# A change to a kernel

A Trainium2 kernel in raw Bass. Each change is traced through the code before it is run; then its result is given, and at the end why.

## The inputs

From the reference program:

~~~python
D_MODEL = 1024
BATCH = 1
SEQ = 512
DEPTH = 1
DEC_BATCH = 8
DEC_SEQ = 1
PAST_LEN = 4096
PAGE_SIZE = 128
PLE_DIM = 256
N_HEADS = 16
QK_NOPE = 64
QK_ROPE = 32
V_HEAD = 64
Q_LORA = 384
KV_LORA = 256
ROPE_THETA = 10000.0
ATTN_SCALE = (QK_NOPE + QK_ROPE) ** -0.5
Q_BLOCK = 128
C_CONV = 512
CONV_WIDTH = 31
CONV_STATE = CONV_WIDTH - 1
N_GROUPS = 4
EXPERTS_PER_GROUP = 8
N_EXPERTS = N_GROUPS * EXPERTS_PER_GROUP
TOP_K = 2
D_EXPERT = 256
MOE_BLOCK = 128
DN_ALPHA = (2 * DEPTH) ** 0.25
DN_BETA = (8 * DEPTH) ** -0.25
LN_EPS = 1e-5
RMS_EPS = 1e-6
NEG_INF = -1e30
OFF_KV = Q_LORA
OFF_KR = OFF_KV + KV_LORA
OFF_CONV = OFF_KR + QK_ROPE
OFF_GA = OFF_CONV + 2 * C_CONV
OFF_GB = OFF_GA + D_MODEL
D_IN = OFF_GB + D_MODEL
IN_OFFSETS = (OFF_KV, OFF_KR, OFF_CONV, OFF_GA, OFF_GB)
kernel_name = "hybrid_conv_mla_hiermoe_deepnorm_step"
~~~

The reference program's inputs, by name, type and shape:

~~~text
x_prompt: float32 [1, 512, 1024]
x_sample: float32 [8, 1, 1024]
cache_ckv: float32 [1, 320, 128, 256]
cache_krope: float32 [1, 320, 128, 32]
state_conv: float32 [1, 8, 30, 512]
page_table: int32 [8, 32]
p_prompt: float32 [1, 1, 512, 256]
p_sample: float32 [1, 8, 1, 256]
w_in: float32 [1, 1024, 3744]
q_norm_g: float32 [1, 384]
w_uq: float32 [1, 384, 1536]
kv_norm_g: float32 [1, 256]
w_uk: float32 [1, 256, 16, 64]
w_uv: float32 [1, 256, 16, 64]
w_o_attn: float32 [1, 1024, 1024]
w_dw: float32 [1, 31, 512]
b_dw: float32 [1, 512]
conv_ln_g: float32 [1, 512]
conv_ln_b: float32 [1, 512]
w_pw2: float32 [1, 512, 1024]
w_out: float32 [1, 1024, 1024]
ln1_g: float32 [1, 1024]
ln1_b: float32 [1, 1024]
w_group: float32 [1, 1024, 4]
w_router: float32 [1, 1024, 32]
w_gate: float32 [1, 32, 1024, 256]
w_up: float32 [1, 32, 1024, 256]
w_down: float32 [1, 32, 256, 1024]
ln2_g: float32 [1, 1024]
ln2_b: float32 [1, 1024]
w_ple_gate: float32 [1, 1024, 1024]
w_ple_proj: float32 [1, 256, 1024]
ple_norm_g: float32 [1, 1024]
~~~

## The kernel

This version passes the check below. Parts that the changes do not touch are left out, as marked.

~~~python
from contextlib import ExitStack
import numpy as np
import concourse.bass as bass
from concourse import mybir
F32 = mybir.dt.float32
I32 = mybir.dt.int32
U32 = mybir.dt.uint32
ALU = mybir.AluOpType
ACT = mybir.ActivationFunctionType
AX = mybir.AxisListType
P = 128
D = 1024
NPR = 512
NS = 8
T = NPR + NS
TH = T // 2
KD = D // P
QL, KVL, ROPE, NOPE, VH = 384, 256, 32, 64, 64
KQ, KKV = QL // P, KVL // P
KR = (KVL + ROPE) // 3
HEADS = 16
PAIRS = HEADS // 2
CC = 512
KC = CC // P
CW = 31
NA = KKV + 1 + KQ + 2 * KC
B_CKV, B_KR, B_CQ, B_CA, B_CB = 0, KKV, KKV + 1, KKV + 1 + KQ, KKV + 1 + KQ + KC
PAIRW = 2 * KQ * P + 2 * KKV * P + 2 * KVL
PAGE, NPAGES = 128, 32
NPOOL = 5 * NS * NPAGES // 4
NEXP, NGRP, EPG, DE = 32, 4, 8, 256
CAP = 64
EPAIRS = NEXP // 2
OVB = 2 * T // CAP
SLOTS = (NEXP + OVB) * CAP
EW = KD * 2 * DE + 2 * D
TILES = 5
ROWS = [P, P, P, P, NS]
N_NRM, LN_STEPS, RND, FD = 10, 10, 13, 8
CONV_STEPS = KC * CW
N_INI = 6
R_EXP, R_EXP2, R_RANK, R_SLOT, R_STEPS = 12, 19, 29, 51, 57
H_X2, H_PLE, H_STEPS, HA_STEPS = 10, 11, 14, 6
SCALE = float((NOPE + ROPE) ** -0.5)
ALPHA = float(2.0 ** 0.25)
LN_EPS, RMS_EPS = 1e-5, 1e-6
BIG = 3.0e38
NEG = -1e30
CI, C1, CU, CM = 0, 128, 256, 384
CTHR = CM + 512
CGID = CTHR + 8
CEID = CGID + 32
CEB = CEID + 32
CM8 = CEB + 32
CTOK = CM8 + 16
CVAL = CTOK + 5
CBLK = CVAL + 5
CSEL = CBLK + 16
NCON = CSEL + 32
VQG, VKG, VBD, VLG, VLB, VDW = 0, 3, 5, 9, 13, 17
NVEC = VDW + KC * CW
A_MIX = 0
A_OT = 4160
A_XT = 8320
A_HT = 12480
A_SIGB = A_HT + B_CA * T
A_EXT = A_HT + NA * T
A_EXS = A_EXT + KC * (CW - 1 + NPR)
A_ACC = A_EXS + KC * NS * CW
A_TMP = A_ACC + KC * T + 80
A_PAIR = A_TMP + 3 * T + 8
A_QT = A_PAIR + 2 * PAIRW
A_KT = A_QT + 4 * T
A_V = A_KT + 4 * NPR
A_P = A_V + 2 * NPR
A_PT = A_P + 2 * 1280
A_KRING = A_PT + 2 * 2048
A_RQ = A_KRING + 2 * 3072
A_SML = A_RQ + T
A_END1 = A_SML + 2053
A_RC = A_PT + 80
A_RS = A_RC + T
A_ERING = A_PAIR
A_SG = A_ERING + 2 * 20 * P
A_S = A_SG + T
A_WUV = A_S + 4104
A_PC = A_WUV + 2048
A_PTS = A_PC + 512
A_OLAT = A_PTS + 512
A_OLT = A_OLAT + 256
A_WO = A_OLT + 512
A_WBIG = A_EXT
A_RT = A_WBIG + 8192
A_X1 = A_RT + 2048
A_LN = A_X1 + TILES * D
A_RW = A_LN + 2048
A_X1T = A_RW + 288
A_W0 = A_X1T + 1024
A_W1 = A_OT
A_XG = A_MIX
A_XGT = A_XG + 2048
A_HS = A_XGT + 1024
A_HTS = A_HS + 512
assert A_HTS + 256 <= A_OT
A_Y = A_W1 + 2 * EW
A_PLT = A_Y + 2048
assert A_PLT + 2 * T <= A_EXT
A_ROWS = A_LN
A_WPP = A_W1
A_PG = A_X1T
A_F = A_W0
ARENA = max(A_END1, A_W0 + 2 * EW)
def decoder_layer(nc, a, o):
    ctx = ExitStack()
    with ctx:
        def sb(name, shape, dt=F32):
            return ctx.enter_context(nc.sbuf_tensor(name, shape, dt))
        def sem(name):
            return ctx.enter_context(nc.semaphore(name))
        arena = sb("arena", [P, ARENA])
        ps = ctx.enter_context(nc.psum_tensor("ps", [P, 8, 512], F32))
        def at(off, n):
            return arena[:, off:off + n]
# ... lines 124 to 126 left out
        eps = sb("eps", [P, 2])
        ident, ones, utri, maskw = con[:, CI:CI + P], con[:, C1:C1 + P], con[:, CU:CU + P], con[:, CM:CM + 512]
# ... lines 129 to 141 left out
        def take(n):
            small[0] += n
            return at(small[0] - n, n)
# ... lines 145 to 157 left out
        POFF = [0, 128, 384, 768]
# ... lines 159 to 162 left out
        def sqc(c):
            return at(A_S + c * T, T)
# ... lines 165 to 171 left out
        S = at(A_S, 4104)
# ... lines 173 to 188 left out
        wpp = at(A_WPP, 2 * D).rearrange("p (k n) -> p k n", k=2)
        x1 = at(A_X1, TILES * D).rearrange("p (t n) -> p t n", t=TILES)
        lnr = at(A_LN, 2 * D).rearrange("p (t n) -> p t n", t=2)
        rw = at(A_RW, KD * 36).rearrange("p (k n) -> p k n", k=KD)
        x1T = at(A_X1T, KD * P).rearrange("p (k n) -> p k n", k=KD)
        plT = at(A_PLT, 2 * T).rearrange("p (k t) -> p k t", k=2)
        bst = sb("bst", [P, 2, 6])
        mv = sb("mv", [P, 2])
        rstd = sb("rstd", [P, 2])
        rt = [A_RT]
        def route(n, dt=F32):
            rt[0] += n
            v = at(rt[0] - n, n)
            return v if dt == F32 else v.bitcast(dt)
        def by_tile(n, dt=F32):
            return route(TILES * n, dt).rearrange("p (t n) -> p t n", t=TILES)
        L = by_tile(40)
        gv, gi, ev, ei = by_tile(8), by_tile(8, U32), by_tile(8), by_tile(8, U32)
        gf = route(TILES)
# ... lines 208 to 214 left out
        gates = sb("gates", [P, 2, TILES])
# ... lines 216 to 222 left out
        wx = [at(A_W0, 2 * EW).rearrange("p (x n) -> p x n", x=2), at(A_W1, 2 * EW).rearrange("p (x n) -> p x n", x=2)]
        xg = at(A_XG, 2 * D).rearrange("p (s n) -> p s n", s=2)
        xgT = at(A_XGT, KD * P).rearrange("p (k n) -> p k n", k=KD)
        sgE = at(A_HS, 256)
        hs = at(A_HS + 256, 256)
        htT = at(A_HTS, 256).rearrange("p (c n) -> p c n", c=2)
        yb = at(A_Y, 2 * D).rearrange("p (s n) -> p s n", s=2)
        ln2r = at(A_ROWS, 2 * D).rearrange("p (t n) -> p t n", t=2)
        pgr = at(A_PG, D)
        fb = at(A_F, 10 * D).rearrange("p (s n) -> p s n", s=10)
        fbT = at(A_F + 9 * D, D).rearrange("p (k n) -> p k n", k=KD)
        zeros = at(A_MIX, D)
        x1d = nc.dram_tensor("x1_scratch", (T, D), F32, kind="Internal").ap()
        ybd = nc.dram_tensor("y_scratch", (SLOTS, D), F32, kind="Internal").ap()
        tokd = nc.dram_tensor("token_of_slot", (SLOTS, 1), F32, kind="Internal").ap()
        s_con = sem("s_con")
        s_x = sem("s_x")
        s_w1 = [sem("s_w1a"), sem("s_w1b")]
        s_ini = sem("s_ini")
# ... lines 242 to 307 left out
        s_yz = sem("s_yz")
        s_tk = sem("s_tk")
        s_tl = sem("s_tl")
        s_out = sem("s_out")
        s_wx = [[sem("s_w00"), sem("s_w01")], [sem("s_w10"), sem("s_w11")]]
        s_plw = sem("s_plw")
        s_plg = sem("s_plg")
        s_gt = [[sem("s_gt00"), sem("s_gt01")], [sem("s_gt10"), sem("s_gt11")]]
        s_h = sem("s_h")
        s_hd = sem("s_hd")
        s_hsc = sem("s_hsc")
        s_yo = [sem("s_yoa"), sem("s_yob")]
        s_own = sem("s_own")
        class Moe:
            def __init__(self, n):
                self.ic = sem(n + "ic")
                self.xg = [sem(n + "xga"), sem(n + "xgb")]
                self.xt = sem(n + "xt")
                self.xa = sem(n + "xa")
                self.xd = sem(n + "xd")
# ... lines 328 to 338 left out
        def kpage(s, j):
            return kring[0:KR, s, j * 3 * P:(j + 1) * 3 * P]
        def vpage(s, j):
            return kring[:, s, j * KVL:(j + 1) * KVL]
        def overflow(eng, blocks, body):
            with eng.Fori(0, OVB // 4) as i:
                for s in range(2):
                    with eng.If(blocks > 4 * i + 2 * s):
                        body(EPAIRS + 2 * i + s, s, EPAIRS // 2 + i)
        block = ctx.enter_context(nc.Block())
        @block.sync
        def _(sp):
# ... lines 351 to 384 left out
            def k_pages(r, g, s):
                sp.load(numbers, pages[0:1, bass.ds(8 * (16 * r + g), 4)])
                for j in range(4):
                    pg = sp.snap(numbers[j], min_val=0, max_val=NPOOL - 1)
                    sp.dma_start(kpage(s, j), a["kT"][bass.ds(pg, 1)].rearrange("a p n -> (a p) n")).then_inc(s_k[s], 16)
            def v_pages(r, g, s):
                sp.load(numbers, pages[0:1, bass.ds(8 * (16 * r + g), 4)])
                for j in range(4):
                    pg = sp.snap(numbers[j], min_val=0, max_val=NPOOL - 1)
                    sp.dma_start(vpage(s, j), a["vc"][bass.ds(pg, 1)].rearrange("a p n -> (a p) n")).then_inc(s_k[s], 16)
# ... lines 395 to 430 left out
            sp.wait_ge(s_mt, KD)
            sp.dma_start(x1[:, 0:4], a["x"][0:NPR].rearrange("(t p) n -> p t n", p=P)).then_inc(s_wb, 16)
            sp.dma_start(x1[0:NS, 4], a["x"][NPR:T]).then_inc(s_wb, 16)
            sp.dma_start(lnr[:], a["lnrows"][:, 0:2]).then_inc(s_wb, 16)
            for x in range(2):
# ... lines 436 to 438 left out
            for t in range(TILES):
                sp.wait_ge(s_fd, FD * (t + 1))
                sp.dma_start(x1d[t * P:t * P + ROWS[t]], x1[0:ROWS[t], t]).then_inc(s_x1, 16)
            sp.wait_ge(s_f, TILES)
            sp.dma_start(wbig[:], a["w_plg"]).then_inc(s_plg, 16)
            sp.dma_start(plT[:], a["plT"]).then_inc(s_plw, 16)
            sp.dma_start(ln2r[:], a["lnrows"][:, 2:4]).then_inc(s_plw, 16)
            sp.wait_ge(s_r, R_STEPS)
            sp.dma_start(pgr[:], a["lnrows"][:, 4]).then_inc(s_plw, 16)
            with sp.Fori(1, EPAIRS // 2) as i:
                for s in range(2):
# ... lines 450 to 455 left out
            def weights(p, s, n):
                sp.wait_ge(moe.y, p - 1)
                sp.sem_inc(s_own, 1)
                for x in range(2):
                    e = sp.value_load(ovi[0:1, bass.ds(2 * (p - EPAIRS) + x, 1)], min_val=0, max_val=NEXP - 1)
                    sp.dma_start(wx[s][:, x], a["wexp"][bass.ds(e, 1)].rearrange("a p n -> (a p) n")
                                 ).then_inc(s_wx[s][x], 16)
            overflow(sp, blocks, weights)
            sp.wait_ge(s_ovr, 1)
            sp.dma_start(wpp[:], a["w_plp"]).then_inc(s_plw, 16)
            for t in range(TILES):
                sp.wait_ge(s_hd, H_STEPS * (t + 1))
                sp.dma_start(o["y"][t * P:t * P + ROWS[t]], fb[0:ROWS[t], 6 + t % 2]).then_inc(s_yo[t % 2], 16)
            sp.wait_ge(s_yo[0], 48)
            sp.wait_ge(s_yo[1], 32)
            sp.wait_ge(s_out, 64)
        @block.tensor
        def _(pe):
            mm = nc.tensor.matmul
            tr = nc.tensor.transpose
            pe.wait_ge(s_x, 32)
            def a_block(b, s, n):
                pe.wait_ge(s_w1[s], 16 * n)
                if not (isinstance(b, int) and b < 2):
                    pe.wait_ge(s_ht, b - 1)
                for k in range(KD):
                    for h in range(2):
                        x = mm(ps[:, 2 * s + h, 0:TH], w1[:, s, k], xT[:, k, h * TH:(h + 1) * TH],
                               start=(k == 0), stop=(k == KD - 1))
                x.then_inc(s_ha, 1)
# ... lines 486 to 502 left out
            WQ, WK, WV, WL = 0, 2 * KQ * P, 2 * KQ * P + KKV * P, 2 * KQ * P + 2 * KKV * P
# ... lines 504 to 519 left out
            def gen_kv(p, s):
                pe.wait_ge(s_ga, 4 * p + 1)
                pe.wait_ge(s_gd, 6 * p + 2)
                for c in range(KKV):
                    mm(ps[:, 0, :], pw[:, s, WK + c * P:WK + (c + 1) * P], hT[:, B_CKV + c, 0:NPR],
                       start=(c == 0), stop=(c == KKV - 1))
                for j in range(4):
                    for c in range(KKV):
                        y = mm(ps[:, 1, j * P:(j + 1) * P], hT[:, B_CKV + c, j * P:(j + 1) * P],
                               pw[:, s, WV + c * P:WV + (c + 1) * P], start=(c == 0), stop=(c == KKV - 1))
                y.then_inc(s_g, 1)
            def gen_lat(p, s):
                pe.wait_ge(s_ga, 4 * p + 4)
                pe.wait_ge(s_gd, 6 * p + 5)
                for x in range(2):
                    for c in range(KKV):
                        y = mm(ps[:, 0, (2 * x + c) * NS:(2 * x + c + 1) * NS],
                               pw[0:64, s, WL + x * KVL + c * P:WL + x * KVL + (c + 1) * P],
                               qT[0:64, s, x, NPR:T], start=True, stop=True)
                y.then_inc(s_g, 1)
# ... lines 540 to 572 left out
            def values(p, s):
                pe.wait_ge(s_ta, 4 * (p + 1))
                pe.wait_ge(s_td, 4 * (p + 1))
                for j in range(4):
                    for x in range(2):
                        y = mm(ps[64 * x:64 * x + 64, 7, j * P:NPR], vv[:, s, j, 64 * x:64 * x + 64],
                               pT[:, x, j, j * P:NPR], start=(j == 0), stop=(j == 3))
                y.then_inc(s_o, 1)
# ... lines 581 to 658 left out
            def k_new(r):
                pe.wait_ge(s_ske, 1 + 17 * r + 15)
                for bb in range(4):
                    for c in range(3):
                        y = mm(ps[32 * bb:32 * bb + 32, 4, 0:1], qcur[:, c, bb], knew[:, c, bb:bb + 1],
                               start=(c == 0), stop=(c == 2))
                y.then_inc(s_sk, 1)
            def v_new(r):
                pe.wait_ge(s_rnd, RND * r + 11)
                pe.wait_ge(s_pte, 1 + 18 * r)
                tr(ps[0:NS, 6, 0:P], pnm[:, :], ident).then_inc(s_pt, 1)
                pe.wait_ge(s_pte, 1 + 18 * r + 1)
                pe.wait_ge(s_on, 1 + r)
                pe.sem_inc(s_own, 1)
                for bb in range(4):
                    y = mm(ps[32 * bb:32 * bb + 32, 7, 0:KVL], pnT[:, 32 * bb:32 * bb + 32], ckvs[:, :],
                           start=True, stop=False)
                y.then_inc(s_ov, 1)
            def v_turn(r, g):
                s = g % 2
                pe.wait_ge(s_pcx, 17 * r + g + 2)
                if g == 0:
                    pe.wait_ge(s_ske, 1 + 17 * r + 17)
                elif g >= 2:
                    pe.wait_ge(s_pte, 1 + 18 * r + g)
                for u in range(2):
                    y = tr(ps[:, 4 + s, u * P:(u + 1) * P], pc[:, s, u * P:(u + 1) * P], ident)
                y.then_inc(s_pt, 1)
# ... lines 687 to 699 left out
            def o_turn(r):
                pe.wait_ge(s_on, 1 + r + 1)
                for c in range(KKV):
                    y = tr(ps[:, 6, c * P:(c + 1) * P], olat[:, c * P:(c + 1) * P], ident)
                y.then_inc(s_pt, 1)
# ... lines 705 to 736 left out
            def b_block(j, s, n):
                pe.wait_ge(s_wo[s], 16 * n)
                if isinstance(j, int) and j < 2:
                    pe.wait_ge(s_da, 1 + 16)
                    pe.wait_ge(s_dd, 1 + 8)
                else:
                    pe.wait_ge(s_bt, j - 1)
                for k in range(KD):
                    for h in range(2):
                        y = mm(ps[:, 2 * s + h, 0:TH], wo[:, s, k], oT[:, k, h * TH:(h + 1) * TH],
                               start=(k == 0), stop=(k == KD - 1))
                y.then_inc(s_b, 1)
# ... lines 749 to 784 left out
            mm(ps[:, 7, 0:TILES * 32], ones, pf[:, 0:TILES].rearrange("p t e -> p (t e)"), start=False, stop=True)
            mm(ps[:, 7, 256:288], ones, pf[:, TILES], start=True, stop=True).then_inc(s_rp, 1)
            pe.wait_ge(s_tl, 16)
            tr(ps[:, 6, 0:SLOTS // P], tokrow[:, :], ident[0:SLOTS // P, 0:SLOTS // P]).then_inc(s_rp, 1)
            def experts(m, p, xslot, n):
                w = wx[xslot]
                pe.wait_ge(m.xg[xslot], 16 * n)
                if not (isinstance(p, int) and p == 0):
                    pe.wait_ge(m.xa, p)
                    pe.wait_ge(m.xd, p)
                for k in range(KD):
                    y = tr(ps[:, k // 4, (k % 4) * P:(k % 4 + 1) * P], xg[:, xslot, k * P:(k + 1) * P], ident)
                y.then_inc(m.xt, 1)
                pe.wait_ge(m.xa, p + 1)
                pe.wait_ge(m.xd, p + 1)
                pe.wait_ge(s_wx[xslot][0], 16 * n)
                pe.wait_ge(s_wx[xslot][1], 16 * n)
                for k in range(KD):
                    for x in range(2):
                        y = mm(ps[64 * x:64 * x + 64, 2, :], xgT[:, k, 64 * x:64 * x + 64],
                               w[:, x, k * 512:(k + 1) * 512], start=(k == 0), stop=(k == KD - 1))
                y.then_inc(m.h, 1)
                pe.wait_ge(m.hs, p + 1)
                for c in range(2):
                    y = tr(ps[:, 4, c * P:(c + 1) * P], hs[:, c * P:(c + 1) * P], ident)
                y.then_inc(m.ht, 1)
                pe.wait_ge(m.he, p + 1)
                if not (isinstance(p, int) and p == 0):
                    pe.wait_ge(m.ya, p)
                    pe.wait_ge(m.yd, p)
                for c in range(2):
                    for h in range(2):
                        for x in range(2):
                            o0 = KD * 512 + c * D + h * 512
                            y = mm(ps[64 * x:64 * x + 64, 6 + h, :], htT[:, c, 64 * x:64 * x + 64],
                                   w[:, x, o0:o0 + 512], start=(c == 0), stop=(c == 1))
                y.then_inc(m.y, 1)
            pe.wait_ge(s_r, R_STEPS)
            for s in range(2):
                experts(moe, s, s, 1)
            with pe.Fori(1, EPAIRS // 2) as i:
                for s in range(2):
                    experts(moe, 2 * i + s, s, i + 1)
            blocks = pe.value_load(ovi[0:1, 16:17], min_val=0, max_val=OVB)
            overflow(pe, blocks, lambda p, s, n: experts(moe, p, s, n + 1))
            pe.wait_ge(s_ovr, 1)
            for t in range(TILES):
                n = ROWS[t]
                if t == 0:
                    pe.wait_ge(s_plw, 64)
                    pe.wait_ge(s_plg, 16)
                else:
                    pe.wait_ge(s_hd, H_STEPS * (t - 1) + H_PLE)
                for k in range(2):
                    for h in range(2):
                        mm(ps[0:n, 2 + h, :], plT[:, k, t * P:t * P + n], wpp[:, k, h * 512:(h + 1) * 512],
                           start=(k == 0), stop=(k == 1))
                pe.wait_ge(s_hd, H_STEPS * t + H_X2)
                for k in range(KD):
                    y = tr(ps[:, 4 + k // 4, (k % 4) * P:(k % 4) * P + n], fb[0:n, 4, k * P:(k + 1) * P], ident[0:n, 0:n])
                y.then_inc(s_h, 1)
                pe.wait_ge(s_hsc, HA_STEPS * t + 3)
                for k in range(KD):
                    for h in range(2):
                        y = mm(ps[0:n, h, :], fbT[:, k, 0:n], wbig[:, k, h * 512:(h + 1) * 512],
                               start=(k == 0), stop=(k == KD - 1))
                y.then_inc(s_h, 1)
        @block.scalar
        def _(act):
            av = nc.scalar.activation
            for b in range(2):
                act.wait_ge(s_ha, b + 1)
                av(hTh[:, b], ps[:, 2 * b:2 * b + 2, 0:TH], ACT.Copy).then_inc(s_ht, 1)
            with act.Fori(1, NA // 2) as i:
                for s in range(2):
                    act.wait_ge(s_ha, 2 * i + s + 1)
                    av(hTh[:, bass.ds(2 * i + s, 1)].rearrange("p a h t -> p (a h) t"), ps[:, 2 * s:2 * s + 2, 0:TH],
                       ACT.Copy).then_inc(s_ht, 1)
            act.wait_ge(s_ht, NA)
            av(tmp[64:128, 0], hT[0:64, B_KR], ACT.Copy).then_inc(s_kro, 1)
            act.wait_ge(s_ini, N_INI)
            act.wait_ge(s_ss, 1)
            av(tmph[:, 1], ps[:, 4:6, 0:TH], ACT.Sqrt, bias=eps[:, 0:1], scale=1.0 / KVL).then_inc(s_rt, 1)
            act.wait_ge(s_ss, 2)
            av(tmph[:, 2], ps[:, 6:8, 0:TH], ACT.Sqrt, bias=eps[:, 0:1], scale=1.0 / QL).then_inc(s_rt, 1)
            for c in range(KC):
                av(hT[:, B_CB + c], hT[:, B_CB + c], ACT.Sigmoid).then_inc(s_u, 1)
            def out_q(p, s, x):
                act.wait_ge(s_g, 4 * p + 1 + 2 * x)
                av(qTh[0:64, s, x], ps[0:64, 0:2, 0:TH], ACT.Copy).then_inc(s_ga, 1)
            def out_k(p, s):
                act.wait_ge(s_g, 4 * p + 2)
                for x in range(2):
                    av(kT[0:64, s, x], ps[64 * x:64 * x + 64, 0, :], ACT.Copy).then_inc(s_ga, 1)
            def soft(p, x):
                hh = 2 * p + x
                for n, i in enumerate((0, 2, 1, 3)):
                    act.wait_ge(s_mx, 4 * hh + n + 1)
                    nc.scalar.mul(nb[:, x, i:i + 1], mx[:, x, i:i + 1], -SCALE).then_inc(s_nb, 1)
                    act.wait_ge(s_nb, 4 * hh + n + 1)
                    q = prob[:, x, POFF[i]:POFF[i] + (i + 1) * P]
                    av(q, q, ACT.Exp, bias=nb[:, x, i:i + 1], scale=SCALE, accum_out=rs[:, x, i:i + 1]).then_inc(s_ex, 1)
            def out_p(p, x):
                hh = 2 * p + x
                if not (isinstance(p, int) and p == 0):
                    act.wait_ge(s_o, p)
                for n, (bank, i) in enumerate(((7, 1), (6, 3))):
                    act.wait_ge(s_tp, 3 * hh + n + 2)
                    av(pT[:, x, 0:i + 1, i * P:(i + 1) * P], ps[:, bank, 0:(i + 1) * P].rearrange("p (j q) -> p j q", q=P),
                       ACT.Copy).then_inc(s_ta, 1)
            def out_o(p):
                act.wait_ge(s_o, p + 1)
                dst = oT[:, p, 0:NPR] if isinstance(p, int) else \
                    oT[:, bass.ds(p, 1), 0:NPR].rearrange("p a t -> p (a t)")
                av(dst, ps[:, 7, :], ACT.Copy).then_inc(s_ot, 1)
            def pair(p, s, first=False, last=False):
                q = 1 - s
# ... lines 902 to 926 left out
            for c in range(KC):
                act.wait_ge(s_ln, 2 + c)
                av(sqc(c), aT[:, c], ACT.Square).then_inc(s_sqc, 1)
            act.wait_ge(s_cm, 2)
            av(tmph[:, 1], ps[:, 4:6, 0:TH], ACT.Sqrt, bias=eps[:, 1:2], scale=1.0 / CC).then_inc(s_sqc, 1)
# ... lines 932 to 940 left out
            def gate(r, jj, u):
                act.wait_ge(s_d, 4 + 12 * r + 3 * jj + u + 1)
                if u == 0:
                    act.wait_ge(s_dd, 1 + 4 * r + jj)
                    av(sgh, ps[:, 0:2, 0:TH], ACT.Sigmoid).then_inc(s_da, 1)
                else:
                    av(sigBh[:, bass.ds(4 * r + jj, 1)].rearrange("p a h t -> p (a h) t"), ps[:, 0:2, 0:TH],
                       ACT.Sigmoid).then_inc(s_da, 1)
            def next_block(s, j):
                act.dma_start(er[:, s], a["wgate"][j].rearrange("a p k m -> (a p) k m")
                              ).then_inc(s_er[s], 16)
            with act.Fori(0, 2) as r:
                for half in range(2):
                    for q in range(6):
# ... lines 955 to 966 left out
                        for g in range(lo, hi):
                            if half == 0:
                                act.wait_ge(s_sk, 17 * r + g + 1)
                                av(S[:, g * 256:(g + 1) * 256], ps[:, 4 + g % 2, 0:256], ACT.Copy).then_inc(s_ske, 1)
                            else:
                                if g == 0:
                                    act.wait_ge(s_rnd, RND * r + 10)
                                    av(rsum[:, 16:17], S[:, 4096:4097], ACT.Exp, bias=sm[:, 1:2],
                                       scale=SCALE).then_inc(s_pcx, 1)
                                if g >= 2:
                                    act.wait_ge(s_pt, 18 * r + g)
                                av(pc[:, g % 2], S[:, g * 256:(g + 1) * 256], ACT.Exp, bias=sm[:, 1:2], scale=SCALE,
                                   accum_out=rsum[:, g:g + 1]).then_inc(s_pcx, 1)
                    if half == 0:
                        act.wait_ge(s_sk, 17 * r + 17)
                        av(S[:, 4096:4097], ps[:, 4, 0:1], ACT.Copy).then_inc(s_ske, 1)
            act.wait_ge(s_os, 1)
            av(oT[:, :, NPR:T], ps[:, 4, 0:PAIRS * NS].rearrange("p (k b) -> p k b", k=PAIRS), ACT.Copy).then_inc(s_ose, 1)
            def x1_out(t):
                n = ROWS[t]
                act.wait_ge(s_fx, t + 1)
                if t >= 1:
                    act.wait_ge(s_fl, t)
                for h in range(2):
                    av(x1T[:, 4 * h:4 * h + 4, 0:n], ps[:, 4 + h, :].rearrange("p (k n) -> p k n", k=4)[:, :, 0:n],
                       ACT.Copy).then_inc(s_fe, 1)
            for t in range(TILES):
                act.wait_ge(s_fd, FD * t + 4)
                av(rstd[0:ROWS[t], 0:1], mv[0:ROWS[t], 1:2], ACT.Sqrt, bias=eps[0:ROWS[t], 1:2]).then_inc(s_fa, 1)
                if t >= 1:
                    x1_out(t - 1)
# ... lines 998 to 1002 left out
            def experts(m, p, xs, n):
                act.wait_ge(m.xt, p + 1)
                av(xgT[:, 0:4], ps[:, 0, :].rearrange("p (k n) -> p k n", k=4), ACT.Copy).then_inc(m.xa, 1)
                act.wait_ge(m.h, p + 1)
                av(sgE, ps[:, 2, 0:DE], ACT.Silu).then_inc(m.sg, 1)
                act.wait_ge(m.y, p + 1)
                if not (isinstance(n, int) and n == 0):
                    act.wait_ge(m.yw[xs], 16 * n)
                av(yb[:, xs, 0:512], ps[:, 6, :], ACT.Copy).then_inc(m.ya, 1)
                act.wait_ge(m.ya, p + 1)
                act.wait_ge(m.yd, p + 1)
                rows = ybd[p * P:(p + 1) * P] if isinstance(p, int) else ybd[bass.ds(p * P, P)]
                act.dma_start(rows, yb[:, xs]).then_inc(m.yw[xs], 16)
# ... lines 1016 to 1022 left out
            blocks = act.value_load(ovi[0:1, 16:17], min_val=0, max_val=OVB)
            def extra(p, s, n):
                experts(moe, p, s, n)
                act.wait_ge(moe.yw[s], 16 * n + 16)
                act.sem_inc(s_own, 1)
            overflow(act, blocks, extra)
            act.wait_ge(moe.yw[0], 16 * EPAIRS // 2)
            act.wait_ge(moe.yw[1], 16 * EPAIRS // 2)
            act.sem_inc(s_ovr, 1)
            for t in range(TILES):
                n = ROWS[t]
                act.wait_ge(s_hd, H_STEPS * t + 6)
                av(rstd[0:n, 0:1], mv[0:n, 1:2], ACT.Sqrt, bias=eps[0:n, 1:2]).then_inc(s_hsc, 1)
                act.wait_ge(s_h, 2 * t + 1)
                for h in range(2):
                    av(fbT[:, 4 * h:4 * h + 4, 0:n], ps[:, 4 + h, :].rearrange("p (k n) -> p k n", k=4)[:, :, 0:n],
                       ACT.Copy).then_inc(s_hsc, 1)
                act.wait_ge(s_h, 2 * t + 2)
                av(fb[0:n, 5], ps[0:n, 0:2, :].rearrange("p h n -> p (h n)"), ACT.Sigmoid).then_inc(s_hsc, 1)
                act.wait_ge(s_hd, H_STEPS * t + H_PLE)
                av(fb[0:n, 8], fb[0:n, 5], ACT.Square, accum_out=rstd[0:n, 0:1]).then_inc(s_hsc, 1)
                act.wait_ge(s_hsc, HA_STEPS * t + 5)
                av(rstd[0:n, 1:2], rstd[0:n, 0:1], ACT.Sqrt, bias=eps[0:n, 0:1], scale=1.0 / D).then_inc(s_hsc, 1)
        @block.vector
        def _(dve):
            v = nc.vector
            v.memset(zeros, 0.0).then_inc(s_ini, 1)
            v.memset(eps[:, 0:1], RMS_EPS).then_inc(s_ini, 1)
            v.memset(eps[:, 1:2], LN_EPS).then_inc(s_ini, 1)
            v.memset(ext[:, :, 0:CW - 1], 0.0).then_inc(s_ini, 1)
            v.memset(qlat, 0.0).then_inc(s_ini, 1)
            v.memset(qrs, 0.0).then_inc(s_ini, 1)
# ... lines 1055 to 1065 left out
            dve.wait_ge(s_nrm, 2)
            v.tensor_tensor(kr, kr, tmp[64:128, 0], ALU.add).then_inc(s_nrm, 1)
            dve.wait_ge(s_rt, 1)
            v.reciprocal(tmp[:, 1], tmp[:, 1]).then_inc(s_nrm, 1)
            dve.wait_ge(s_nrm, 4)
            for c in range(KKV):
# ... lines 1072 to 1074 left out
            dve.wait_ge(s_rt, 2)
            v.reciprocal(tmp[:, 2], tmp[:, 2]).then_inc(s_nrm, 1)
            dve.wait_ge(s_nrm, 7)
            for c in range(KQ):
# ... lines 1079 to 1081 left out
            def glu():
                for c in range(KC):
                    dve.wait_ge(s_u, c + 1)
                    v.tensor_tensor(ext[:, c, CW - 1:CW - 1 + NPR], hT[:, B_CA + c, 0:NPR], hT[:, B_CB + c, 0:NPR],
                                    ALU.mult).then_inc(s_gl, 1)
                    v.tensor_tensor(exs[:, c, :, CW - 1], hT[:, B_CA + c, NPR:T], hT[:, B_CB + c, NPR:T],
                                    ALU.mult).then_inc(s_gl, 1)
            def conv_s():
                e3 = exw.rearrange("p (b w) -> p b w", b=NS)
                for c in range(KC):
                    w = vec[:, VDW + c * CW:VDW + (c + 1) * CW].unsqueeze(1).to_broadcast([P, NS, CW])
                    dve.wait_ge(s_gl, 2 * c + 2)
                    v.tensor_tensor(e3, exs[:, c], w, ALU.mult).then_inc(s_sc, 1)
                    dve.wait_ge(s_sc, 3 * c + 1)
                    v.tensor_reduce(aT[:, c, NPR:T], e3, AX.X, ALU.add).then_inc(s_sc, 1)
                    dve.wait_ge(s_sc, 3 * c + 2)
                    v.tensor_scalar(aT[:, c, NPR:T], aT[:, c, NPR:T], vec[:, VBD + c:VBD + c + 1], None,
                                    ALU.add).then_inc(s_sc, 1)
            def out_q(p, s, x):
                dve.wait_ge(s_g, 4 * p + 1 + 2 * x)
                v.tensor_tensor(qTh[64:128, s, x], ps[64:128, 0:2, 0:TH],
                                rq[64:128].rearrange("p (h t) -> p h t", h=2), ALU.mult).then_inc(s_gd, 1)
                dve.wait_ge(s_gd, 6 * p + 1 + 3 * x)
                dst = qrr[64:128, :, 2 * p + x] if isinstance(p, int) else \
                    qrr[64:128, :, bass.ds(2 * p + x, 1)].rearrange("p b a -> p (b a)")
                v.tensor_copy(dst, qT[64:128, s, x, NPR:T]).then_inc(s_gd, 1)
            def out_v(p, s):
                dve.wait_ge(s_g, 4 * p + 2)
                v.tensor_copy(vf[:, s], ps[:, 1, :]).then_inc(s_gd, 1)
            def out_lat(p):
                dve.wait_ge(s_g, 4 * p + 4)
                for x in range(2):
                    sl = slice(2 * p + x, 2 * p + x + 1) if isinstance(p, int) else bass.ds(2 * p + x, 1)
                    y = v.tensor_copy(qlat[:, :, :, sl].rearrange("p c b a -> p c (b a)"),
                                      ps[:, 0, 16 * x:16 * x + 16].rearrange("p (c b) -> p c b", b=NS))
                y.then_inc(s_gd, 1)
            def masks(p, x):
                hh = 2 * p + x
                if not (isinstance(p, int) and p == 0):
                    dve.wait_ge(s_tp, 3 * (hh - 1))
                for n, i in enumerate((0, 2, 1, 3)):
                    dve.wait_ge(s_s, 3 * hh + (1, 1, 2, 3)[n])
                    dve.sem_inc(s_own, 1)
                    bank, c0 = (2, 3, 2, 4)[i], P if i == 2 else 0
                    w = (i + 1) * P
                    v.tensor_tensor_reduce(prob[:, x, POFF[i]:POFF[i] + w], ps[:, bank, c0:c0 + w], maskw[:, 512 - w:512],
                                           1.0, -BIG, ALU.add, ALU.max, mx[:, x, i:i + 1]).then_inc(s_mx, 1)
            def scale(p, x):
                hh = 2 * p + x
                for n, i in enumerate((0, 2, 1, 3)):
                    dve.wait_ge(s_ex, 4 * hh + n + 1)
                    v.reciprocal(rr[:, x, i:i + 1], rs[:, x, i:i + 1]).then_inc(s_rc, 1)
                    dve.wait_ge(s_rc, 4 * hh + n + 1)
                    q = prob[:, x, POFF[i]:POFF[i] + (i + 1) * P]
                    v.tensor_scalar(q, q, rr[:, x, i:i + 1], None, ALU.mult).then_inc(s_pr, 1)
            def out_p(p, x):
                hh = 2 * p + x
                if not (isinstance(p, int) and p == 0):
                    dve.wait_ge(s_o, p)
                dve.wait_ge(s_tp, 3 * hh + 1)
                for i in (0, 2):
                    c0 = P if i == 2 else 0
                    v.tensor_copy(pT[:, x, 0:i + 1, i * P:(i + 1) * P],
                                  ps[:, 5, c0:c0 + (i + 1) * P].rearrange("p (j q) -> p j q", q=P)).then_inc(s_td, 1)
# ... lines 1146 to 1214 left out
            def gated(r, jj):
                dve.wait_ge(s_d, 4 + 12 * r + 3 * jj + 2)
                dve.wait_ge(s_da, 1 + 8 * r + 2 * jj + 1)
                v.tensor_tensor(mixh[:, bass.ds(4 * r + jj, 1)].rearrange("p a h t -> p (a h) t"),
                                ps[:, 2:4, 0:TH], sgh, ALU.mult).then_inc(s_dd, 1)
# ... lines 1220 to 1255 left out
            def b_block(j, s):
                dve.wait_ge(s_b, j + 1)
                sl = slice(j, j + 1) if isinstance(j, int) else bass.ds(j, 1)
                if not (isinstance(j, int) and j == 0):
                    dve.wait_ge(s_mt, j)
                v.tensor_tensor(sgh, ps[:, 2 * s:2 * s + 2, 0:TH],
                                sigBh[:, sl].rearrange("p a h t -> p (a h) t"), ALU.mult).then_inc(s_bt, 1)
                dve.wait_ge(s_bt, j + 1)
                m = mixT[:, sl].rearrange("p a t -> p (a t)")
                v.tensor_tensor(m, m, sg, ALU.add).then_inc(s_mt, 1)
# ... lines 1266 to 1270 left out
            def norm(n, x, stats_sem, base, root_sem, root_n, g, b):
                for hh in range(2):
                    v.bn_stats(bst[0:n, hh], x[:, hh * 512:(hh + 1) * 512]).then_inc(stats_sem, 1)
                dve.wait_ge(stats_sem, base + 2)
                v.bn_aggr(mv[0:n], bst[0:n].rearrange("p h s -> p (h s)")).then_inc(stats_sem, 1)
                dve.wait_ge(root_sem, root_n)
                v.reciprocal(rstd[0:n, 1:2], rstd[0:n, 0:1]).then_inc(stats_sem, 1)
                dve.wait_ge(stats_sem, base + 4)
                v.tensor_scalar(x, x, mv[0:n, 0:1], rstd[0:n, 1:2], ALU.subtract, ALU.mult).then_inc(stats_sem, 1)
                dve.wait_ge(stats_sem, base + 5)
                v.tensor_tensor(x, x, g[0:n], ALU.mult).then_inc(stats_sem, 1)
                dve.wait_ge(stats_sem, base + 6)
                v.tensor_tensor(x, x, b[0:n], ALU.add).then_inc(stats_sem, 1)
            def logits(t):
                n = ROWS[t]
                dve.wait_ge(s_fl, t + 1)
                v.tensor_copy(L[0:n, t, 0:4], ps[0:n, 6, 0:4]).then_inc(s_r, 1)
                v.tensor_copy(L[0:n, t, 8:40], ps[0:n, 6, 4:36]).then_inc(s_r, 1)
# ... lines 1289 to 1308 left out
            def step(ins):
                ins.then_inc(s_r, 1)
                count[0] += 1
                dve.wait_ge(s_r, count[0])
            dve.wait_ge(s_r, count[0])
            def b3(x, n):
                return x.unsqueeze(2).to_broadcast([P, TILES, n])
            def cb(off, n):
                return con[:, off:off + n].unsqueeze(1).to_broadcast([P, TILES, n])
# ... lines 1318 to 1380 left out
            def experts(m, p, xs, n):
                dve.wait_ge(m.xt, p + 1)
                v.tensor_copy(xgT[:, 4:8], ps[:, 1, :].rearrange("p (k n) -> p k n", k=4)).then_inc(m.xd, 1)
                dve.wait_ge(m.sg, p + 1)
                v.tensor_tensor(hs, ps[:, 2, DE:2 * DE], sgE, ALU.mult).then_inc(m.hs, 1)
                dve.wait_ge(m.ht, p + 1)
                v.tensor_copy(htT, ps[:, 4, 0:256].rearrange("p (c n) -> p c n", c=2)).then_inc(m.he, 1)
                dve.wait_ge(m.y, p + 1)
                if not (isinstance(n, int) and n == 0):
                    dve.wait_ge(m.yw[xs], 16 * n)
                v.tensor_copy(yb[:, xs, 512:1024], ps[:, 7, :]).then_inc(m.yd, 1)
            for s in range(2):
                experts(moe, s, s, 0)
            with dve.Fori(1, EPAIRS // 2) as i:
                for s in range(2):
                    experts(moe, 2 * i + s, s, i)
            blocks = dve.value_load(ovi[0:1, 16:17], min_val=0, max_val=OVB)
            overflow(dve, blocks, lambda p, s, n: experts(moe, p, s, n))
            dve.wait_ge(s_plw, 64)
            for t in range(TILES):
                n, b = ROWS[t], H_STEPS * t
                dve.wait_ge(s_gt[t % 2][0], 16 * (t // 2 + 1))
                v.tensor_scalar(fb[0:n, t % 2], fb[0:n, t % 2], gates[0:n, 0, t:t + 1], None, ALU.mult).then_inc(s_hd, 1)
                dve.wait_ge(s_hd, b + 1)
                dve.wait_ge(s_gt[t % 2][1], 16 * (t // 2 + 1))
                v.scalar_tensor_tensor(out=fb[0:n, 8], in0=fb[0:n, 2 + t % 2], scalar=gates[0:n, 1, t:t + 1],
                                       in1=fb[0:n, t % 2], op0=ALU.mult, op1=ALU.add).then_inc(s_hd, 1)
                dve.wait_ge(s_hd, b + 2)
                x = fb[0:n, 4]
                v.scalar_tensor_tensor(out=x, in0=x1[0:n, t], scalar=ALPHA, in1=fb[0:n, 8], op0=ALU.mult,
                                       op1=ALU.add).then_inc(s_hd, 1)
                dve.wait_ge(s_hd, b + 3)
                norm(n, x, s_hd, b + 3, s_hsc, HA_STEPS * t + 1, ln2r[:, 0], ln2r[:, 1])
                dve.wait_ge(s_hsc, HA_STEPS * t + 4)
                v.tensor_tensor(fb[0:n, 5], fb[0:n, 5], ps[0:n, 2:4, :].rearrange("p h n -> p (h n)"),
                                ALU.mult).then_inc(s_hd, 1)
                dve.wait_ge(s_hsc, HA_STEPS * t + 6)
                v.reciprocal(rstd[0:n, 1:2], rstd[0:n, 1:2]).then_inc(s_hd, 1)
                dve.wait_ge(s_hd, b + 12)
                if t >= 2:
                    dve.wait_ge(s_yo[t % 2], 16 * (t // 2))
                y = fb[0:n, 6 + t % 2]
                v.scalar_tensor_tensor(out=y, in0=fb[0:n, 5], scalar=rstd[0:n, 1:2], in1=pgr[0:n], op0=ALU.mult,
                                       op1=ALU.mult).then_inc(s_hd, 1)
                dve.wait_ge(s_hd, b + 13)
                v.tensor_tensor(y, y, x, ALU.add).then_inc(s_hd, 1)
        @block.gpsimd
        def _(pool):
            gp = nc.gpsimd
            pool.wait_ge(s_nrm, 3)
            for s in range(2):
                for x in range(2):
                    gp.tensor_copy(kT[64:128, s, x], hT[64:128, B_KR, 0:NPR]).then_inc(s_kf, 1)
            numbers = [pool.alloc_register(f"pool_page{j}") for j in range(4)]
            def k_pages(r, g, s):
                pool.load(numbers, pages[0:1, bass.ds(8 * (16 * r + g) + 4, 4)])
                for j in range(4):
                    pg = pool.snap(numbers[j], min_val=0, max_val=NPOOL - 1)
                    pool.dma_start(kpage(s, 4 + j), a["kT"][bass.ds(pg, 1)].rearrange("a p n -> (a p) n")
                                   ).then_inc(s_kp[s], 16)
            def v_pages(r, g, s):
                pool.load(numbers, pages[0:1, bass.ds(8 * (16 * r + g) + 4, 4)])
                for j in range(4):
                    pg = pool.snap(numbers[j], min_val=0, max_val=NPOOL - 1)
                    pool.dma_start(vpage(s, 4 + j), a["vc"][bass.ds(pg, 1)].rearrange("a p n -> (a p) n")
                                   ).then_inc(s_kp[s], 16)
# ... lines 1447 to 1469 left out
            for t in range(TILES):
                n = ROWS[t]
                for k in range(2):
                    gp.indirect_dma_start(tokd, bass.IndirectOffsetOnAxis(ap=slotu[0:n, k, t:t + 1], axis=0),
                                         con[0:n, CTOK + t:CTOK + t + 1], None).then_inc(s_tk, 16)
            pool.wait_ge(s_tk, 32 * TILES)
            pool.wait_ge(s_r, R_SLOT + 2)
# ... lines 1477 to 1479 left out
            def gather(m, p, xs):
                sl = slice(p, p + 1) if isinstance(p, int) else bass.ds(p, 1)
                if not (isinstance(p, int) and p < 2):
                    pool.wait_ge(m.xt, p - 1)
                gp.tensor_copy(idc[:, xs:xs + 1], idx[:, sl]).then_inc(m.ic, 1)
                pool.wait_ge(m.ic, p + 1)
                pool.sem_inc(s_own, 1)
                gp.indirect_dma_start(xg[:, xs], None, x1d, bass.IndirectOffsetOnAxis(ap=idc[:, xs:xs + 1], axis=0)
                                      ).then_inc(m.xg[xs], 16)
            for s in range(2):
                gather(moe, s, s)
            with pool.Fori(1, EPAIRS // 2) as i:
                for s in range(2):
                    gather(moe, 2 * i + s, s)
            blocks = pool.value_load(ovi[0:1, 16:17], min_val=0, max_val=OVB)
            overflow(pool, blocks, lambda p, s, n: gather(moe, p, s))
            pool.wait_ge(s_ovr, 1)
            for t in range(TILES):
                n = ROWS[t]
                if t >= 2:
                    pool.wait_ge(s_hd, H_STEPS * (t - 2) + 2)
                for k in range(2):
                    gp.indirect_dma_start(fb[0:n, 2 * k + t % 2], None, ybd,
                                         bass.IndirectOffsetOnAxis(ap=slotu[0:n, k, t:t + 1], axis=0)
                                         ).then_inc(s_gt[t % 2][k], 16)
def constants():
    con = np.zeros((P, NCON), np.float32)
    q = np.arange(P)
    con[:, CI:CI + P] = np.eye(P)
    con[:, C1:C1 + P] = 1.0
# ... lines 1510 to 1534 left out
def chunks(w, p=P):
    return w.reshape(-1, p, w.shape[-1]).transpose(1, 0, 2)
# ... lines 1537 to 1544 left out
    def blocks(w):
        return chunks(w).reshape(P, -1, w.shape[1] // P, P).transpose(2, 0, 1, 3)
# ... lines 1547 to 1551 left out
    def by_pair(w):
        return w.reshape(KKV, P, PAIRS, 2 * w.shape[-1]).transpose(2, 1, 0, 3).reshape(PAIRS, P, -1)
# ... lines 1554 to 1556 left out
    gates = np.concatenate([blocks(w_in[:, o_ga:o_ga + D]), blocks(i["w_pw2"][0]), blocks(w_in[:, o_ga + D:])], 2)
# ... lines 1558 to 1581 left out
OUTS = {"y": (T, D), "ckv": (P, KKV, T), "krope": (ROPE, T), "conv_p": (P, KC, CW - 1), "conv_s": (P, KC, NS, CW)}
def kernel(**inputs):
# ... lines 1584 to 1587 left out
    a = {n: nc.dram_tensor(f"in_{n}", v.shape, mybir.dt.from_np(v.dtype), kind="ExternalInput").ap()
         for n, v in arrays.items()}
    o = {n: nc.dram_tensor(f"out_{n}", s, F32, kind="ExternalOutput").ap() for n, s in OUTS.items()}
# ... lines 1591 to 1601 left out
~~~

## The check

Each version is built for the chip and then run in the instruction-level simulator with its race detector on. The run must end, and the outputs must be finite and agree with the reference within bounds. A version can fail by a data race, a semaphore race, a deadlock, NaN or inf, wrong values, a read of memory that it has not written, or a refusal by the build. The simulator fills memory that was never written with NaN and refuses most reads of bytes that still belong to an earlier tile. The race detector takes semaphore waits and drains, with what follows from them, as order. Queue order serves between TensorE's matmuls and transposes, except in the row-tile case below; on another engine it does not order a compute instruction's write after an earlier compute instruction's read, whatever the distance. It also counts as data races, when nothing orders them, two engines on one PSUM bank and 32-partition quadrant, reads included; two matmuls from different row tiles of one tiling mode into one bank and quadrant; and two Pool instructions in which different Q7 cores both read or both write the same 16 partitions, the cores being counted from each operand's start partition. A wait on an engine's compute instruction covers its earlier compute instructions. Most reads of SBUF or PSUM bytes last written under another tensor's name are refused, padding included.

## Change 1, to the kernel above

~~~diff
--- before.py
+++ after.py
@@ -40,7 +40,7 @@
 CONV_STEPS = KC * CW
 N_INI = 6
 R_EXP, R_EXP2, R_RANK, R_SLOT, R_STEPS = 12, 19, 29, 51, 57
-H_X2, H_PLE, H_STEPS, HA_STEPS = 10, 11, 14, 6
+HF_STEPS, HB_STEPS = 10, 4
 SCALE = float((NOPE + ROPE) ** -0.5)
 ALPHA = float(2.0 ** 0.25)
 LN_EPS, RMS_EPS = 1e-5, 1e-6
@@ -104,7 +104,7 @@
 assert A_HTS + 256 <= A_OT
 A_Y = A_W1 + 2 * EW
 A_PLT = A_Y + 2048
-assert A_PLT + 2 * T <= A_EXT
+assert A_PLT + 2 * T <= A_EXT and 12 * D <= 2 * EW
 A_ROWS = A_LN
 A_WPP = A_W1
 A_PG = A_X1T
@@ -195,6 +195,7 @@
         bst = sb("bst", [P, 2, 6])
         mv = sb("mv", [P, 2])
         rstd = sb("rstd", [P, 2])
+        rms = sb("rms", [P, 2])
         rt = [A_RT]
         def route(n, dt=F32):
             rt[0] += n
@@ -229,7 +230,8 @@
         yb = at(A_Y, 2 * D).rearrange("p (s n) -> p s n", s=2)
         ln2r = at(A_ROWS, 2 * D).rearrange("p (t n) -> p t n", t=2)
         pgr = at(A_PG, D)
-        fb = at(A_F, 10 * D).rearrange("p (s n) -> p s n", s=10)
+        fb = at(A_F, 12 * D).rearrange("p (s n) -> p s n", s=12)
+        FX = (4, 10)
         fbT = at(A_F + 9 * D, D).rearrange("p (k n) -> p k n", k=KD)
         zeros = at(A_MIX, D)
         x1d = nc.dram_tensor("x1_scratch", (T, D), F32, kind="Internal").ap()
@@ -314,8 +316,12 @@
         s_plg = sem("s_plg")
         s_gt = [[sem("s_gt00"), sem("s_gt01")], [sem("s_gt10"), sem("s_gt11")]]
         s_h = sem("s_h")
-        s_hd = sem("s_hd")
-        s_hsc = sem("s_hsc")
+        s_hf = sem("s_hf")
+        s_hr = sem("s_hr")
+        s_hc = sem("s_hc")
+        s_hg = sem("s_hg")
+        s_hs = sem("s_hs")
+        s_hb = sem("s_hb")
         s_yo = [sem("s_yoa"), sem("s_yob")]
         s_own = sem("s_own")
         class Moe:
@@ -464,7 +470,7 @@
             sp.wait_ge(s_ovr, 1)
             sp.dma_start(wpp[:], a["w_plp"]).then_inc(s_plw, 16)
             for t in range(TILES):
-                sp.wait_ge(s_hd, H_STEPS * (t + 1))
+                sp.wait_ge(s_hb, HB_STEPS * (t + 1))
                 sp.dma_start(o["y"][t * P:t * P + ROWS[t]], fb[0:ROWS[t], 6 + t % 2]).then_inc(s_yo[t % 2], 16)
             sp.wait_ge(s_yo[0], 48)
             sp.wait_ge(s_yo[1], 32)
@@ -828,22 +834,26 @@
             blocks = pe.value_load(ovi[0:1, 16:17], min_val=0, max_val=OVB)
             overflow(pe, blocks, lambda p, s, n: experts(moe, p, s, n + 1))
             pe.wait_ge(s_ovr, 1)
+            pe.wait_ge(s_plw, 64)
+            pe.wait_ge(s_plg, 16)
             for t in range(TILES):
-                n = ROWS[t]
-                if t == 0:
-                    pe.wait_ge(s_plw, 64)
-                    pe.wait_ge(s_plg, 16)
-                else:
-                    pe.wait_ge(s_hd, H_STEPS * (t - 1) + H_PLE)
+                n, b = ROWS[t], 2 + 4 * (t % 2)
+                if t >= 2:
+                    pe.wait_ge(s_hb, HB_STEPS * (t - 2) + 1)
                 for k in range(2):
                     for h in range(2):
-                        mm(ps[0:n, 2 + h, :], plT[:, k, t * P:t * P + n], wpp[:, k, h * 512:(h + 1) * 512],
+                        mm(ps[0:n, b + h, :], plT[:, k, t * P:t * P + n], wpp[:, k, h * 512:(h + 1) * 512],
                            start=(k == 0), stop=(k == 1))
-                pe.wait_ge(s_hd, H_STEPS * t + H_X2)
+                pe.wait_ge(s_hf, HF_STEPS * (t + 1))
+                if t >= 1:
+                    pe.wait_ge(s_hc, 2 * t)
                 for k in range(KD):
-                    y = tr(ps[:, 4 + k // 4, (k % 4) * P:(k % 4) * P + n], fb[0:n, 4, k * P:(k + 1) * P], ident[0:n, 0:n])
+                    y = tr(ps[:, 4 + k // 4, (k % 4) * P:(k % 4) * P + n], fb[0:n, FX[t % 2], k * P:(k + 1) * P],
+                           ident[0:n, 0:n])
                 y.then_inc(s_h, 1)
-                pe.wait_ge(s_hsc, HA_STEPS * t + 3)
+                pe.wait_ge(s_hc, 2 * (t + 1))
+                if t >= 1:
+                    pe.wait_ge(s_hg, t)
                 for k in range(KD):
                     for h in range(2):
                         y = mm(ps[0:n, h, :], fbT[:, k, 0:n], wbig[:, k, h * 512:(h + 1) * 512],
@@ -1029,20 +1039,32 @@
             act.wait_ge(moe.yw[0], 16 * EPAIRS // 2)
             act.wait_ge(moe.yw[1], 16 * EPAIRS // 2)
             act.sem_inc(s_ovr, 1)
-            for t in range(TILES):
+            def front(t):
                 n = ROWS[t]
-                act.wait_ge(s_hd, H_STEPS * t + 6)
-                av(rstd[0:n, 0:1], mv[0:n, 1:2], ACT.Sqrt, bias=eps[0:n, 1:2]).then_inc(s_hsc, 1)
+                act.wait_ge(s_hf, HF_STEPS * t + 6)
+                av(rstd[0:n, 0:1], mv[0:n, 1:2], ACT.Sqrt, bias=eps[0:n, 1:2]).then_inc(s_hr, 1)
+            def turned(t):
+                n = ROWS[t]
                 act.wait_ge(s_h, 2 * t + 1)
                 for h in range(2):
                     av(fbT[:, 4 * h:4 * h + 4, 0:n], ps[:, 4 + h, :].rearrange("p (k n) -> p k n", k=4)[:, :, 0:n],
-                       ACT.Copy).then_inc(s_hsc, 1)
+                       ACT.Copy).then_inc(s_hc, 1)
+            front(0)
+            turned(0)
+            for t in range(TILES):
+                n = ROWS[t]
+                if t + 1 < TILES:
+                    front(t + 1)
                 act.wait_ge(s_h, 2 * t + 2)
-                av(fb[0:n, 5], ps[0:n, 0:2, :].rearrange("p h n -> p (h n)"), ACT.Sigmoid).then_inc(s_hsc, 1)
-                act.wait_ge(s_hd, H_STEPS * t + H_PLE)
-                av(fb[0:n, 8], fb[0:n, 5], ACT.Square, accum_out=rstd[0:n, 0:1]).then_inc(s_hsc, 1)
-                act.wait_ge(s_hsc, HA_STEPS * t + 5)
-                av(rstd[0:n, 1:2], rstd[0:n, 0:1], ACT.Sqrt, bias=eps[0:n, 0:1], scale=1.0 / D).then_inc(s_hsc, 1)
+                if t >= 1:
+                    act.wait_ge(s_hs, 2 * t)
+                av(fb[0:n, 5], ps[0:n, 0:2, :].rearrange("p h n -> p (h n)"), ACT.Sigmoid).then_inc(s_hg, 1)
+                if t + 1 < TILES:
+                    turned(t + 1)
+                act.wait_ge(s_hb, HB_STEPS * t + 1)
+                av(fb[0:n, 8], fb[0:n, 5], ACT.Square, accum_out=rms[0:n, 0:1]).then_inc(s_hs, 1)
+                act.wait_ge(s_hs, 2 * t + 1)
+                av(rms[0:n, 1:2], rms[0:n, 0:1], ACT.Sqrt, bias=eps[0:n, 0:1], scale=1.0 / D).then_inc(s_hs, 1)
         @block.vector
         def _(dve):
             v = nc.vector
@@ -1397,33 +1419,39 @@
             blocks = dve.value_load(ovi[0:1, 16:17], min_val=0, max_val=OVB)
             overflow(dve, blocks, lambda p, s, n: experts(moe, p, s, n))
             dve.wait_ge(s_plw, 64)
+            def front(t):
+                n, b = ROWS[t], HF_STEPS * t
+                dve.wait_ge(s_gt[t % 2][0], 16 * (t // 2 + 1))
+                v.tensor_scalar(fb[0:n, t % 2], fb[0:n, t % 2], gates[0:n, 0, t:t + 1], None, ALU.mult).then_inc(s_hf, 1)
+                dve.wait_ge(s_hf, b + 1)
+                dve.wait_ge(s_gt[t % 2][1], 16 * (t // 2 + 1))
+                v.scalar_tensor_tensor(out=fb[0:n, 11], in0=fb[0:n, 2 + t % 2], scalar=gates[0:n, 1, t:t + 1],
+                                       in1=fb[0:n, t % 2], op0=ALU.mult, op1=ALU.add).then_inc(s_hf, 1)
+                dve.wait_ge(s_hf, b + 2)
+                x = fb[0:n, FX[t % 2]]
+                v.scalar_tensor_tensor(out=x, in0=x1[0:n, t], scalar=ALPHA, in1=fb[0:n, 11], op0=ALU.mult,
+                                       op1=ALU.add).then_inc(s_hf, 1)
+                dve.wait_ge(s_hf, b + 3)
+                norm(n, x, s_hf, b + 3, s_hr, t + 1, ln2r[:, 0], ln2r[:, 1])
+            front(0)
             for t in range(TILES):
-                n, b = ROWS[t], H_STEPS * t
-                dve.wait_ge(s_gt[t % 2][0], 16 * (t // 2 + 1))
-                v.tensor_scalar(fb[0:n, t % 2], fb[0:n, t % 2], gates[0:n, 0, t:t + 1], None, ALU.mult).then_inc(s_hd, 1)
-                dve.wait_ge(s_hd, b + 1)
-                dve.wait_ge(s_gt[t % 2][1], 16 * (t // 2 + 1))
-                v.scalar_tensor_tensor(out=fb[0:n, 8], in0=fb[0:n, 2 + t % 2], scalar=gates[0:n, 1, t:t + 1],
-                                       in1=fb[0:n, t % 2], op0=ALU.mult, op1=ALU.add).then_inc(s_hd, 1)
-                dve.wait_ge(s_hd, b + 2)
-                x = fb[0:n, 4]
-                v.scalar_tensor_tensor(out=x, in0=x1[0:n, t], scalar=ALPHA, in1=fb[0:n, 8], op0=ALU.mult,
-                                       op1=ALU.add).then_inc(s_hd, 1)
-                dve.wait_ge(s_hd, b + 3)
-                norm(n, x, s_hd, b + 3, s_hsc, HA_STEPS * t + 1, ln2r[:, 0], ln2r[:, 1])
-                dve.wait_ge(s_hsc, HA_STEPS * t + 4)
-                v.tensor_tensor(fb[0:n, 5], fb[0:n, 5], ps[0:n, 2:4, :].rearrange("p h n -> p (h n)"),
-                                ALU.mult).then_inc(s_hd, 1)
-                dve.wait_ge(s_hsc, HA_STEPS * t + 6)
-                v.reciprocal(rstd[0:n, 1:2], rstd[0:n, 1:2]).then_inc(s_hd, 1)
-                dve.wait_ge(s_hd, b + 12)
+                if t + 1 < TILES:
+                    front(t + 1)
+                n, b = ROWS[t], HB_STEPS * t
+                dve.wait_ge(s_hg, t + 1)
+                p0 = 2 + 4 * (t % 2)
+                v.tensor_tensor(fb[0:n, 5], fb[0:n, 5], ps[0:n, p0:p0 + 2, :].rearrange("p h n -> p (h n)"),
+                                ALU.mult).then_inc(s_hb, 1)
+                dve.wait_ge(s_hs, 2 * t + 2)
+                v.reciprocal(rms[0:n, 1:2], rms[0:n, 1:2]).then_inc(s_hb, 1)
+                dve.wait_ge(s_hb, b + 2)
                 if t >= 2:
                     dve.wait_ge(s_yo[t % 2], 16 * (t // 2))
                 y = fb[0:n, 6 + t % 2]
-                v.scalar_tensor_tensor(out=y, in0=fb[0:n, 5], scalar=rstd[0:n, 1:2], in1=pgr[0:n], op0=ALU.mult,
-                                       op1=ALU.mult).then_inc(s_hd, 1)
-                dve.wait_ge(s_hd, b + 13)
-                v.tensor_tensor(y, y, x, ALU.add).then_inc(s_hd, 1)
+                v.scalar_tensor_tensor(out=y, in0=fb[0:n, 5], scalar=rms[0:n, 1:2], in1=pgr[0:n], op0=ALU.mult,
+                                       op1=ALU.mult).then_inc(s_hb, 1)
+                dve.wait_ge(s_hb, b + 3)
+                v.tensor_tensor(y, y, fb[0:n, FX[t % 2]], ALU.add).then_inc(s_hb, 1)
         @block.gpsimd
         def _(pool):
             gp = nc.gpsimd
@@ -1497,7 +1525,7 @@
             for t in range(TILES):
                 n = ROWS[t]
                 if t >= 2:
-                    pool.wait_ge(s_hd, H_STEPS * (t - 2) + 2)
+                    pool.wait_ge(s_hf, HF_STEPS * (t - 2) + 2)
                 for k in range(2):
                     gp.indirect_dma_start(fb[0:n, 2 * k + t % 2], None, ybd,
                                          bass.IndirectOffsetOnAxis(ap=slotu[0:n, k, t:t + 1], axis=0)
~~~

### Trace

1. The hunks, in order.
- Constants: `H_*`/`HA_STEPS` become `HF_STEPS, HB_STEPS = 10, 4`.
- An assert adds `12 * D <= 2 * EW`.
- New `rms` tensor, [P, 2].
- `fb` grows from 10 to 12 slots; `FX = (4, 10)`; `fbT` stays in slot 9.
- `s_hd`, `s_hsc` become `s_hf`, `s_hr`, `s_hc`, `s_hg`, `s_hs`, `s_hb`.
- sync: the store waits on `s_hb`.
- tensor: the `plT` product alternates banks 2,3 and 6,7; the transposes use banks 4,5 and the gate product banks 0,1.
- scalar: `front`, `turned` and a pipelined loop.
- vector: `front(t + 1)` is issued before the back part of tile t; the sum goes to slot 11.
- gpsimd: the gather waits on `s_hf`.

2. Space. EW = 8·512 + 2048 = 6144 words, so 2·EW = 12288 = 12·1024. `fb` ends exactly at `A_W0 + 2 * EW`, which `ARENA` includes. Slots 0–3 hold gathers, 4 and 10 x, 5 the gate, 6 and 7 y, 8 the square's output, 9 `fbT`, 11 the sum; none overlap. `rms` adds 8 bytes per partition. Slots 10 and 11 lie over weights of `wx[0]`. Their first writer is DVE `front(0)`, behind `s_gt`; the gathers are issued after `pool.wait_ge(s_ovr, 1)`, which follows the `moe.yw` waits. The expert matmuls are finished by then. Closed.

3. Counts. One vector `front` gives three increments plus seven from `norm` (two stats, aggregate, reciprocal, three elementwise), making 10. The aggregate is b+6, matching `act.wait_ge(s_hf, HF_STEPS * t + 6)`. `s_hr` gives one per tile, matching `t + 1`. The back part gives multiply, reciprocal, y and add: 4. `s_hc` gives 2, `s_hs` 2, `s_hg` 1 and `s_h` 2 per tile. `s_plw` reaches 64 through plT, ln2r, pgr and wpp. Each new semaphore is incremented only by compute instructions of one engine, so no wait can be met by a competing increment.

4. PSUM. At t=0 the `plT` product writes banks 2,3 and at t=1 banks 6,7. The last expert readers of 6,7 are covered by `s_ovr`, since Act waits `m.ya` and `m.yd` before each row store and then `moe.yw`. At t=2 banks 2,3 wait for `s_hb` 1, the multiply of tile 0. At t=4 they wait for 9, the multiply of tile 2. Banks 4,5 are rewritten after `s_hc` 2t. Banks 0,1 are rewritten after `s_hg` t, the sigmoid of t-1. No bank pair is left open.

5. Can the engines block one another? For t=0, DVE runs `front(0)`, Act supplies `s_hr` 1, and PE transposes at `s_hf` 10. Act `turned(0)` gives `s_hc` 2 and PE reaches `s_h` 2. Act's `front(1)` needs `s_hf` 16 from DVE's `front(1)`, which needs nothing of back(0). Then `turned(1)` needs PE at `s_hf` 20, again before back(0). Back(0) then needs `s_hg` 1 and `s_hs` 2, while Act's square needs only `s_hb` 1. Middle trips repeat this; at t=4 `front(5)` and `turned(5)` are skipped on both sides. The chain moves.

6. Statistics. Does DVE overwrite `mv` or `rstd` while they are in use? `norm` waits base+5 and base+6 before its later steps, so the reader of `mv` and `rstd[:, 1:2]` has finished before the next `front`. Act's read of `mv` precedes `s_hr`, on which DVE waits. Act's next write of `rstd[:, 0:1]` follows `s_hf` 10(t+1)+6, past the reciprocal at 10t+7. Moving the rms values to `rms` keeps the interleaved norm apart. Square(t) rewrites `rms[:, 0:1]` after Act's own wait at `s_hs` 2t, and Sqrt(t) rewrites `rms[:, 1:2]` after `s_hb` 4t+1, which follows y(t-1).

7. Slots 4 and 10. `front(t + 2)` writes the slot that the final add of back(t) reads. DVE queue order alone would not serve, but it waits `s_hf` b+1 and b+2 on instructions issued after back(t), and such a wait covers earlier ones. PE's transpose read precedes `s_hg` t+1, waited on by back(t). `fbT` is rewritten by `turned(t + 1)` after `s_h` 2t+2, so the gate matmuls are done. Gathers into slots 0–3 wait for `s_hf` 10(t-2)+2, the reader of both rows. y slots wait for `s_yo`. These close.

8. Slot 5 has one copy. Who reads it for tile t-1 before `Sigmoid` of tile t rewrites it? The readers are DVE's multiply (`s_hb` 4(t-1)+1), Act's `Square` (`s_hs` 2t-1) and DVE's y, `in0=fb[0:n, 5], scalar=rms[0:n, 1:2]` (`s_hb` 4(t-1)+3). The added guard is `act.wait_ge(s_hs, 2 * t)`, Act's own Sqrt of t-1. That covers the first two, as Square itself followed the multiply. The y read starts only after the same Sqrt, so the guard does not cover it.

9. Middle trip, t=1: Act first runs `front(2)`, waiting `s_hf` 26. DVE issues `front(2)` in its trip t=1, after back(0). That wait therefore covers y(0) and its read of slot 5. The same holds for t=2 and t=3 (`s_hf` 36 and 46). The hidden cover is thus the wait inside `front(t + 1)`.

10. Last trip, t=4: `if t + 1 < TILES` is false, so that wait is absent. Act waits `s_h` 10 and `s_hs` 8. `s_h` 10 comes from PE, which had waited for `s_hb` 9 (back(2)), `s_hf` 50, `s_hc` 10 and `s_hg` 4. `front(4)` was issued by DVE before back(3), so `s_hf` 50 says nothing of y(3). Act's earlier `s_hb` wait in trip 3 was 13, only the multiply. `turned(4)` waited `s_h` 9, likewise without back(3). y(3) increments `s_hb` to 15, which nobody on this path awaits.

11. Result of step 10: DVE reads `fb[0:128, 5]` for tile 3 while Act may write `fb[0:8, 5]` for tile 4. Partitions 0–7 and all 1024 columns overlap. The Trainium skill's architecture page says that engines run in parallel and are ordered only through semaphores. From `s_hs` 8 DVE still has its reciprocal and a wait before y(3), whereas Act may go straight to the sigmoid. No edge goes the other way either, and y(3) must come first.

12. Weighing. Space, counts, PSUM, statistics and progress close. The one open pair is sigmoid of tile 4 against y of tile 3 in slot 5. The missing order is a property of the waits on every schedule, although damage to values depends on timing. The race detector is expected to report it before any value comparison, so a data race is forecast.

Verdict before the run: it fails with a data race (chance of passing: 4 in 100).

### Result

The version failed with a data race.

~~~text
RaceCondition: Single-core race (core 0)
WRITE(arena) without proper synchronization with prior op READ(arena) which is DVE instruction #866, but this WRITE is only synchronized with DVE instructions through #864.
Prior Instruction I-6324 : DVE TensorScalarPtr wait:S[s_yob]>=16 out=[dt.float32@arena_set+45648:[[50768, 128], [1, 1024]]] in=[dt.float32@arena_set+43600:[[50768, 128], [1, 1024]], dt.float32@rms_set+1:[[2, 128], [1, 1]], dt.float32@arena_set+37456:[[50768, 128], [1, 1024]]] op0=AluOpType.mult reverse0=False op1=AluOpType.mult reverse1=False apply_transpose=False is_tensor_scalar_addr=False is_scalar_tensor_tensor=True is_tensor_tensor_scan=False negate_second_output=False  update:S[s_hb]++1
Current Instruction I-4121 : ACT Activation wait:S[s_hs]>=8 out=[dt.float32@arena_set+43600:[[50768, 8], [1, 1024]]] in=[dt.float32@ps_set:[[4096, 8], [1, 1024]], 0, 1, 0] func=ActivationFunctionType.Sigmoid  update:S[s_hg]++1
~~~

## Trying a fix

Step 10 found this fault. Instruction I-6324 is DVE's y(3), #866, reading slot 5 (`arena_set+43600`); I-4121 is Act's tile-4 `Sigmoid`, writing 8 partitions there. Its `S[s_hs]>=8` reaches only #864, the tile-3 multiply. A repair needs y(t-1), `s_hb` 4(t-1)+3, before the write.

~~~diff
--- before.py
+++ after.py
@@ -1059,4 +1059,5 @@
                 if t >= 1:
                     act.wait_ge(s_hs, 2 * t)
+                    act.wait_ge(s_hb, HB_STEPS * (t - 1) + 3)
                 av(fb[0:n, 5], ps[0:n, 0:2, :].rearrange("p h n -> p (h n)"), ACT.Sigmoid).then_inc(s_hg, 1)
                 if t + 1 < TILES:
~~~

At t=4 the new wait asks for `s_hb` 15, the increment of y(3), so the sigmoid follows #866. No cycle arises: y(t-1) needs `s_hg` t, `s_hs` 2t and older stores, all supplied before Act's wait. The final add waits at b+3, so its increment is ordered after the counted ones. No space or total changes. The remaining risk is a second fault behind this one, but the other slots, banks and statistics close on recount. Chance of passing: 94 in 100.

The patched version passed the check.

The run confirms that the added `act.wait_ge(s_hb, HB_STEPS * (t - 1) + 3)` closes the race and that no second fault stood behind it in the simulator; the patched version was not run on a chip. The patch cures the fault and keeps the whole split. It gives up only the racing overlap on the last trip. The kept `s_hs` wait is now implied, since y follows a reciprocal that waits for the same count.

## Why change 1 failed

The rule is the check's: on different engines, a write needs a wait that covers the last read of the same bytes. The Trainium skill's architecture page likewise calls unsynchronised concurrent access a real hazard, so a chip could read overwritten gate values (not run). Before the change, Act's tile t began at `H_STEPS * t + 6` on the one semaphore `s_hd`, past all 14 steps of tile t-1.

The trace in hindsight. The forecast was right, by the right cause. Step 10 decided it, with steps 8 and 9 isolating the last trip; recounted, `s_hb` 13 and 15, `s_hf` 50, `s_hc` 10 and `s_hg` 4 hold. One false step: step 2 says of slots 10 and 11 "Their first writer is DVE `front(0)`". With `FX = (4, 10)`, `front(0)` writes slots 4 and 11; slot 10 is first written by `front(1)`, still behind `s_ovr` through `s_gt`, so the conclusion stands. The result settles the slot 5 pair. The pass of the patched version raises no objection in the simulator to the space, PSUM, statistics and progress closures of steps 2 to 7.

To carry over. When a per-tile loop is split into a front and a back running one tile apart, check each reused buffer against its last readers on every trip, the final one included, where the skipped `front(t + 1)` takes its waits away.
